# A change to a kernel

A Trainium2 kernel in raw Bass. Each change is traced through the code before it is run; then its result is given, and at the end why.

## The inputs

From the reference program:

~~~python
D_MODEL = 2048
BATCH = 1
SEQ = 128
DEPTH = 2
DEC_BATCH = 1
DEC_SEQ = 256
PAST_LEN = 128
GRID_W = 64
HEAD_DIM = 128
A_Q_HEADS = 8
A_KV_HEADS = 2
B_HEADS = 8
A_WIDTH = A_Q_HEADS * HEAD_DIM
A_KV_WIDTH = A_KV_HEADS * HEAD_DIM
B_WIDTH = B_HEADS * HEAD_DIM
L0_WIDTH = A_WIDTH + B_WIDTH
L0_IN = A_WIDTH + 2 * A_KV_WIDTH + 3 * B_WIDTH + L0_WIDTH
NA_WIN_H = 8
NA_WIN_W = 16
MLA_HEADS = 16
Q_LORA = 512
KV_LORA = 512
QK_NOPE = 128
QK_ROPE = 64
V_DIM = 128
L1_WIDTH = MLA_HEADS * V_DIM
L1_IN = Q_LORA + KV_LORA + QK_ROPE + L1_WIDTH
Q_BLOCK = 128
ROPE_THETA = 10000.0
EPS = 1e-6
NEG_INF = -1e30
kernel_name = 'hybrid_diffusion_prefix_step'
_drawn_inputs = setup_inputs
def setup_inputs(seed: int = 0) -> dict:
    key = jax.random.key(seed)
    ks = jax.random.split(key, 28)
    f32 = jnp.float32
    def nrm(k, shape, scale=1.0):
        return jax.random.normal(k, shape, f32) * scale
    def gain(k, n):
        return 1.0 + 0.05 * jax.random.normal(k, (n,), f32)
    D = D_MODEL
    return {
        'x_prompt': nrm(ks[0], (BATCH, SEQ, D)),
        'x_sample': nrm(ks[1], (DEC_BATCH, DEC_SEQ, D)),
        'cache_l0_a_k': nrm(ks[2], (DEC_BATCH, PAST_LEN, A_KV_HEADS, HEAD_DIM)),
        'cache_l0_a_v': nrm(ks[3], (DEC_BATCH, PAST_LEN, A_KV_HEADS, HEAD_DIM)),
        'cache_l0_b_k': nrm(ks[4], (DEC_BATCH, PAST_LEN, B_HEADS, HEAD_DIM)),
        'cache_l0_b_v': nrm(ks[5], (DEC_BATCH, PAST_LEN, B_HEADS, HEAD_DIM)),
        'cache_l1_ckv': nrm(ks[6], (DEC_BATCH, PAST_LEN, KV_LORA)),
        'cache_l1_krope': nrm(ks[7], (DEC_BATCH, PAST_LEN, QK_ROPE)),
        'c': nrm(ks[8], (DEC_BATCH, D)),
        'c_ctx': nrm(ks[9], (D,)),
        'l0_norm': gain(ks[10], D),
        'l0_ada_w': nrm(ks[11], (D, 3 * D), 0.5 * D ** -0.5),
        'l0_ada_b': nrm(ks[12], (3 * D,), 0.02),
        'l0_w_in': nrm(ks[13], (D, L0_IN), D ** -0.5),
        'l0_q_norm': gain(ks[14], HEAD_DIM),
        'l0_k_norm': gain(ks[15], HEAD_DIM),
        'l0_rpb': nrm(ks[16], (B_HEADS, 2 * NA_WIN_H - 1, 2 * NA_WIN_W - 1), 0.2),
        'l0_w_out': nrm(ks[17], (L0_WIDTH, D), L0_WIDTH ** -0.5),
        'l1_norm': gain(ks[18], D),
        'l1_ada_w': nrm(ks[19], (D, 3 * D), 0.5 * D ** -0.5),
        'l1_ada_b': nrm(ks[20], (3 * D,), 0.02),
        'l1_w_in': nrm(ks[21], (D, L1_IN), D ** -0.5),
        'l1_q_a_norm': gain(ks[22], Q_LORA),
        'l1_w_q_b': nrm(ks[23], (Q_LORA, MLA_HEADS * (QK_NOPE + QK_ROPE)), Q_LORA ** -0.5),
        'l1_kv_a_norm': gain(ks[24], KV_LORA),
        'l1_w_kv_b': nrm(ks[25], (KV_LORA, MLA_HEADS * (QK_NOPE + V_DIM)), KV_LORA ** -0.5),
        'l1_w_out': nrm(ks[26], (L1_WIDTH, D), L1_WIDTH ** -0.5),
        'final_norm': gain(ks[27], D),
    }
def setup_inputs(seed=0):
    import zlib
    import numpy as np
    out = dict(_drawn_inputs(seed))
    spreads = {}
    factors = {'cache_l0_a_k': 8.0,
     'cache_l0_a_v': 8.0,
     'cache_l0_b_k': 38.88,
     'cache_l0_b_v': 32.144,
     'cache_l1_ckv': 5.829,
     'cache_l1_krope': 8.0,
     'l0_q_norm': 8.0,
     'l0_rpb': 64.0,
     'l1_q_a_norm': 8.0,
     'l1_w_q_b': 2.676}
    for name, (base, spread) in spreads.items():
        noise = np.random.default_rng([zlib.crc32(name.encode()), seed]).standard_normal(out[name].shape)
        drawn = base * np.exp(spread * noise) if base else spread * noise
        out[name] = __import__('jax').numpy.asarray(drawn.astype(out[name].dtype))
    for name, factor in factors.items():
        out[name] = (out[name] * factor).astype(out[name].dtype)
    return out
~~~

## The kernel

This version passes the check below. Parts that the changes do not touch are left out, as marked.

~~~python
from contextlib import ExitStack
import numpy as np
import concourse.bass as bass
from concourse import mybir
F32 = mybir.dt.float32
F32R = mybir.dt.float32r
ALU = mybir.AluOpType
ACT = mybir.ActivationFunctionType
X = mybir.AxisListType.X
P = 128
D = 2048
KT = D // P
CH = 512
NT = 3
# ... lines 15 to 17 left out
GRID_W = 64
# ... lines 19 to 24 left out
SLOT = 1024
SPC = KT * CH // SLOT
KPS = SLOT // CH
RAW_RING, HI_RING, ADA_RING = 6, 3, 7
ADA_PAIRS = 5
# ... lines 30 to 36 stand in the diff
SC0 = HEAD ** -0.5
SC1 = (HEAD + ROPE) ** -0.5
GROUP = 4
LATENT = TOK - P
UNITS = GROUP * NT
# ... lines 42 to 44 left out
N_A, N_B, N_OUT, N_GATE, N_H = 2, 2, D // CH, D // CH, 4
EARLY = 12
LAST = 3
Y_CUT = D // 2
W_KV = 0
W_QA = W_KV + SPC
W_A = W_QA + SPC
W_B = W_A + N_A * 2 * SPC
W_O0 = W_B + (N_B * 4 - 1) * SPC
# ... lines 54 to 96 left out
RES_0, ROWS_0 = 1, 1
# ... lines 98 to 108 left out
def need(eng, sem, count):
    if count > 0:
        eng.wait_ge(sem, count)
# ... lines 112 to 118 left out
        self.before = Pair(index - 1) if index > 0 else None
# ... lines 120 to 131 left out
def build(nc, t_in, t_out):
    ctx = ExitStack()
    with ctx:
# ... lines 135 to 192 left out
        rows = sb("rows", [P, 6, CH])
# ... lines 194 to 226 left out
        gathered = sb("gathered", [P, 8])
        column = sb("column", [P, 33])
# ... lines 229 to 237 stand in the diff
        ada_flat = ada.rearrange("p r n -> p (r n)")
        ada_pair = [ada_flat[:, 2 * q * SLOT:2 * (q + 1) * SLOT] for q in range(3)]
# ... lines 240 to 247 left out
        AD = bank("ada_bank")
        S = [bank("scores0"), bank("scores1")]
        TB = bank("turned")
        OB = bank("attended")
        BX = [S[0], S[1], TB, OB]
        PAIR_BANKS = G + [AD]
        QB = [S[0], S[1], OB]
# ... lines 255 to 263 left out
        v_in = [sem(f"v_in{i}") for i in range(V_RING)]; v_used = sem("v_used")
        gv_in = [sem(f"gv_in{i}") for i in range(V_RING)]; gv_used = sem("gv_used")
        column_set = sem("column_set"); summed = sem("summed")
        rows_free = sem("rows_free")
# ... lines 268 to 271 left out
        evac = sem("evac")
# ... lines 273 to 281 left out
        gate_done = sem("gate_done")
# ... lines 283 to 292 left out
        o_made = sem("o_made"); o_gated = sem("o_gated"); o_hi = sem("o_hi"); o_low = sem("o_low")
        grow_out = sem("grow_out"); gbc_in = sem("gbc_in"); res_in = sem("res_in")
        res_done = sem("res_done"); x1_out = sem("x1_out"); x1_last = [sem(f"x1_last{t}") for t in range(NT)]; y_left = sem("y_left"); y_right = sem("y_right"); gained = sem("gained")
        y_out = sem("y_out"); fn_in = sem("fn_in"); lc_in = sem("lc_in"); gain_in = sem("gain_in")
        x1_dram = nc.dram_tensor("x1_scratch", [P, NT, D], F32, kind="Internal").ap()
# ... lines 298 to 316 stand in the diff
        sums_at += [W_O0 + j for j in sorted(sums_in_out)]
        V_END = len(SUMS) * KT
# ... lines 319 to 336 left out
        def stack(head):
            if head < 2 * N_H:
# ... lines 339 to 353 left out
        def _(sp):
# ... lines 355 to 369 left out
            for e in range(1, SLICES):
                for half in range(2):
                    load_w(2 * e - 2 + half)
                    for q in range(2):
                        load_ada(SPC // 2 * e + 2 * half + q)
            load_w(W_A - 2)
            load_w(W_A - 1)
# ... lines 377 to 382 left out
            def load_spare():
                for n, place in enumerate(spare):
                    sp.dma_start(place, t_in["ada_all"][3 * HALVES + n]
# ... lines 386 to 393 stand in the diff
                at = 3 * HALVES + 2 * (KT - V_GATE + v % V_GATE) + v // V_GATE
                sp.dma_start(gate_ring[:, v % V_RING, :], t_in["ada_all"][at]).then_inc(gv_in[v % V_RING], 16)
            for w in range(W_A, W_A + 2):
                load_w(w)
            sp.wait_ge(ada_used, 2 * HALVES)
            in_order = list(visits)
            load_visit(visits[in_order[0]])
            for v in range(V_RING):
                load_sum(v)
            for w in range(W_A + 2, W_END):
                load_w(w)
                slot = w - RAW_RING
                if slot in in_order[:-1]:
                    load_visit(visits[in_order[in_order.index(slot) + 1]])
                for v in range(V_RING, V_END):
                    if sums_at[v - V_RING] == slot:
                        load_sum(v)
                if slot == W_O0 + 2 * SPC:
                    sp.wait_ge(o_done, N_UH)
                    load_spare()
                if slot == W_QL + LAST:
# ... lines 415 to 419 left out
            for t in range(NT):
# ... lines 421 to 425 left out
                sp.dma_start(out[:, Y_CUT:D], u[:, t, Y_CUT:D]).then_inc(y_out, 16)
            sp.wait_ge(y_out, 96)
        @block.tensor
        def _(pe):
# ... lines 430 to 512 left out
            def ada_visit(slot):
                if slot not in visits:
                    return
                q = visits[slot]
                if q == 0:
                    need(pe, rows_free, ROWS_0)
                    need(pe, slice_copied, SLICES)
                for i in range(VISIT):
                    k, half = 2 * q + i // 2, i % 2
                    p = VISIT * q + i
                    landed(pe, p_in, p)
                    for gg in range(2):
# ... lines 525 to 536 stand in the diff
                if k == SHARED - 1:
                    last.then_inc(spare_used, 1)
            def add_partitions(bank_, half, sums):
                for gg in range(2):
                    g = 2 * half + gg
                    for v in range(2):
# ... lines 543 to 555 stand in the diff
                pe.wait_ge(x_free, X_QN)
                for half in range(2):
                    last = add_partitions(S[0], half, [[gate_acc[:, half, v, gg * CH:(gg + 1) * CH]
                                                        for gg in range(2)] for v in range(2)])
                last.then_inc(summed, 1)
            def ada_slice(e, visits):
                for v in visits:
                    if v == 0:
                        need(pe, slice_copied, e)
                    for half in range(2):
                        at = SPC * e + 2 * v + half
                        landed(pe, ada_in, at // 2)
                        slot = ada_pair[at // 2 % ADA_PAIRS][:, at % 2 * SLOT:(at % 2 + 1) * SLOT]
                        for kk in range(KPS):
                            k = 4 * v + 2 * half + kk
                            g = k % 4
                            last = pe.matmul(AD[32 * g:32 * g + 32, :], silu_c[:, k, :],
                                             slot[:, kk * CH:(kk + 1) * CH],
                                             start=(v == 0), stop=(v == 3), tile_position=(0, 32 * g))
                        last.then_inc(ada_used, 1)
            def gather_slice(e):
                need(pe, slice_copied, e + 1)
                need(pe, t_free, T_M + e)
                turn(TB, [rows[:, e % 2, b * P:(b + 1) * P] for b in range(4)]).then_inc(t_done, 1)
            def turn_tokens(k):
                if k >= len(QB):
                    before = k - len(QB)
# ... lines 583 to 608 left out
            def gate_slot(i, j):
# ... lines 610 to 612 left out
                for b in range(GROUP):
                    if j == 0:
                        pe.wait_ge(evac, M_G + i * GROUP + b - 3)
# ... lines 616 to 675 left out
            def first_chunks(e, c, tiles=range(NT)):
                if e == 0 and c == 1:
                    for half in range(2):
                        pe.wait_ge(x0_free[half], KT // 2)
# ... lines 680 to 695 left out
            for i in range(N_A):
# ... lines 697 to 717 left out
                for n in range(UNITS):
                    prob_turn(n0 + n, n % NT, tau + (1 + GROUP + n))
                    if n + 2 < UNITS:
# ... lines 721 to 725 left out
                    for piece in (2 * n, 2 * n + 1):
                        j = piece // NT
                        chunk_slot((W_A + SPC + j + i * (2 * SPC)), j, m + NT, tiles=[piece % NT])
                    for j in beside(n):
                        ada_visit(W_A + SPC + j + i * (2 * SPC))
                attend_a(UNITS - 1)
            for i in range(N_B):
                w0, m = W_B + i * 4 * SPC, (M_B + i * 4 * NT)
                tau, n0 = (T_B + i * T_B_PER), (N_UB + i * UNITS)
                for j in range(3 * SPC):
                    if j == 3 * SPC - 1:
                        need(pe, t_free, tau + 2 * GROUP)
                        if i == N_B - 1:
                            pe.wait_ge(x_free, X_U0 + EARLY)
# ... lines 740 to 747 stand in the diff
                        need(pe, evac, m)
                        turn_in(tau + h, token_blocks(stage[0], h * P))
                    if SPC + 1 <= j < SPC + 5:
                        h = j - SPC - 1
                        need(pe, evac, m + NT)
# ... lines 753 to 755 left out
                    if i == N_B - 1 and early_u0(j):
# ... lines 757 to 765 left out
                for n in range(UNITS):
                    prob_turn(n0 + n, n % NT, tau + (2 * GROUP + n))
                    if n + 2 < UNITS:
# ... lines 769 to 771 left out
                    if i == N_B - 1:
# ... lines 773 to 777 left out
                attend_b(UNITS - 1)
            finish_turned_chunk(X_U0, W_O0, M_O0, UNITS // NT, N_UH, T_H)
            for i in range(N_OUT - 1):
# ... lines 781 to 789 stand in the diff
            first_latent_chunk()
# ... lines 791 to 797 stand in the diff
                if k > 0:
                    pe.matmul(*low, start=False, stop=False)
                last = pe.matmul(AD[:, 0:TOK], kr_pair[:, k].rearrange("p s n -> p (s n)"), act_hi[:, k, :],
# ... lines 801 to 804 left out
            for i in range(N_GATE - 1):
                for j in range(SPC):
                    gate_slot(i, j)
                    if i == 0 and j == 0:
                        pe.wait_ge(evac, M_KR + 1)
# ... lines 810 to 816 stand in the diff
            for j in range(SPC):
                gate_slot(N_GATE - 1, j)
# ... lines 819 to 825 left out
            def rope_chunk(c):
# ... lines 827 to 829 left out
                for j in range(R_SLOTS):
# ... lines 831 to 833 left out
                    for t in range(NT):
                        if j == 0:
                            pe.wait_ge(evac, m + t + 1 - 4)
                        rows_t = slice(t * P, (t + 1) * P)
# ... lines 838 to 846 left out
            def turn_rope(index):
                c = index // 4
                pe.wait_ge(evac, M_R + (c + 1) * NT)
# ... lines 850 to 853 left out
            def pair_product(g, c):
# ... lines 855 to 860 left out
                pe.wait_ge(evac, g.m + c + 1 - 4)
# ... lines 862 to 929 left out
            def pair_attention(g, following):
                for t in range(NT):
# ... lines 932 to 940 left out
                    if following is None:
                        if t == 0:
                            pe.wait_ge(pair_low, PAIR_PRODUCTS * 2 * N_H - 1)
# ... lines 944 to 955 left out
                    if following is None:
                        if t == 0:
                            pe.wait_ge(pair_low, PAIR_PRODUCTS * 2 * N_H)
# ... lines 959 to 983 left out
        def _(act):
# ... lines 985 to 1019 left out
            def evacuate(m, w, outs, scale=1.0, banks=G):
                for t, out in enumerate(outs):
                    tile_done(m, w, t)
                    copy(out, banks[t][:], scale).then_inc(evac, 1)
            def evacuate_gate(m, w, col, tiles=range(NT), banks=G):
                for t in tiles:
                    tile_done(m, w, t)
                    copy(u[:, t, col:col + CH], banks[t][:], 0.5)
                    act.activation(stage[1][:, t, :], banks[t][:], ACT.Tanh, scale=0.5).then_inc(evac, 1)
# ... lines 1029 to 1047 left out
            def square_sums(rows_, sizes, at, width, before):
                for t, tile in enumerate(sizes):
                    if before + t > 0:
                        act.wait_ge(ss_ready, before + t)
# ... lines 1052 to 1061 left out
            def copy_slice(e):
                act.wait_ge(ada_used, SPC * (e + 1))
                need(act, t_done, T_M + e - 1)
                copy(rows[:, e % 2, :], AD[:]).then_inc(slice_copied, 1)
# ... lines 1066 to 1090 left out
            act.wait_ge(evac, NT)
# ... lines 1092 to 1095 left out
            for i in range(N_A):
                m, tau, n0 = (M_A + i * (2 * NT)), (T_A + i * T_A_PER), (N_UA + i * UNITS)
                for j in range(SPC):
# ... lines 1099 to 1106 left out
                    if j == 1:
# ... lines 1108 to 1111 left out
                        copy(k_group, v4[:, :, slice(i * HEAD, i * HEAD + HEAD)]).then_inc(group_copied, 1)
# ... lines 1113 to 1139 left out
            for i in range(N_B):
                m, tau = (M_B + i * 4 * NT), (T_B + i * T_B_PER)
                n0 = (N_UB + i * UNITS)
                for j in range(3 * SPC):
# ... lines 1144 to 1161 left out
                    if i == N_B - 1:
                        for k in early_u0(j):
                            turned_high(X_U0 + k, act_hi[:, k, :], TOK)
# ... lines 1165 to 1171 stand in the diff
                        evacuate_gate(m + (2 * NT), w_gate, i * CH + N_A * CH, [0, 1])
                    prob_copy(n0 + n, n % NT, tau + (2 * GROUP + n))
                    if n + 2 < UNITS:
                        exponent(n0 + (n + 2), (n + 2) % NT, NEAR)
                    if n == 0:
                        evacuate_gate(m + (2 * NT), w_gate, i * CH + N_A * CH, [2])
                    for j in beside(n) if i < N_B - 1 else []:
# ... lines 1179 to 1182 left out
                    if i == N_B - 1 and n % NT == 1:
                        split_hi(W_O0 + 2 + n // NT)
            def chunk_squares(i, res, sums, tiles=range(NT)):
                cols = slice(i * CH, i * CH + CH)
                for t in tiles:
                    need(act, res_done, res + t + 1)
                    need(act, ss_ready, sums + t)
                    act.activation(prob[:, 0:2, :].rearrange("p a n -> p (a n)")[:, 0:CH], u[:, t, cols],
                                   ACT.Square, accum_out=ss[:, slice(i * NT + t, i * NT + t + 1)])\
# ... lines 1192 to 1218 left out
            act.wait_ge(v_used, V_END)
# ... lines 1220 to 1237 left out
            for c in range(2):
                for j in range(4 if c == 0 else 0, SPC):
                    if j == SPC - 1 and c == 0:
                        evacuate(M_QL, (W_QL + j), [stage[0][:, t, :] for t in range(NT)])
                    if j == SPC - 1 and c == 1:
                        act.wait_ge(vb_out, N_B * 16)
                        evacuate((M_QL + NT), (W_QL + SPC + j), [v4[:, kt, :] for kt in KEY_TILE])
                    split_hi(W_QL + c * SPC + j + 2)
            for t in range(NT):
                act.wait_ge(evac, M_QL + 1 + t)
# ... lines 1248 to 1250 left out
            copy(krot, AD[:, 0:TOK]).then_inc(evac, 1)
            split_hi(W_G + 1)
            for t in range(NT):
                act.wait_ge(evac, M_QL + NT + 1 + t)
                act.wait_ge(ss_ready, SS_LAT - 2 * NT + 1 + t)
                act.activation(stage[1][:, t, :], v4[:, KEY_TILE[t], :], ACT.Square,
                               accum_out=ss[:, NT + t:NT + t + 1]).then_inc(ss_ready, 1)
            for i in range(N_GATE):
# ... lines 1259 to 1265 stand in the diff
                            turned_high(X_CKV + j - 4, ckv_hi[:, j - 4, :], KEYS)
                    split_hi(W_G + i * SPC + j + 2)
                act.wait_ge(gate_done, (N_A + N_B) * NT + i * GROUP)
# ... lines 1269 to 1271 left out
                for b in range(GROUP):
# ... lines 1273 to 1279 left out
                    act.activation(gate_tanh[:, b, :], PAIR_BANKS[b][:, 0:TOK], ACT.Tanh, scale=0.5)\
                        .then_inc(evac, 1)
            turned_high(X_KR, kr_hi[:], KEYS)
            act.wait_ge(gate_done, (N_A + N_B) * NT + N_GATE * GROUP)
# ... lines 1284 to 1290 left out
            def rope_high(index):
                act.wait_ge(x_done, X_R + (index if index < 6 else 7) + 1)
                for h in range(2):
                    high, _, half = stack_halves(index, h)
                    copy(high, bank_of(X_R + index)[half, 0:TOK]).then_inc(rope_hi, 1)
            def pair_out(g, c):
# ... lines 1297 to 1303 left out
                if c < 2:
                    copy(qT[:, h + c, 0:P], bank_[:, 0:P], SC1)
                    copy(q_hi[:, h + c, P:TOK], bank_[:, P:TOK], SC1).then_inc(evac, 1)
                elif c < 4:
                    copy(kT[:, h + c - 2, 0:P], bank_[:, 0:P])
                    copy(k_hi[:, h + c - 2, P:KEYS], bank_[:, P:KEYS]).then_inc(evac, 1)
                elif c == 4:
                    copy(v4[:, 0, h * P:(h + 2) * P], bank_[:, 0:2 * P])
                    copy(v_hi[:, 1, h * P:(h + 2) * P], bank_[:, 2 * P:4 * P]).then_inc(evac, 1)
                else:
                    copy(v_hi[:, 2:4, h * P:(h + 2) * P],
                         bank_[:].rearrange("p (t d) -> p t d", t=2)).then_inc(evac, 1)
# ... lines 1316 to 1326 left out
            def turned_p_high(g, n):
                if n < 4:
                    need(act, o_made, 4 * (g.index - 1) + 3 + n % 2)
                if g.index == N_H and n == 2:
                    act.wait_ge(o_low, 2 * N_H)
# ... lines 1332 to 1337 left out
            def pair_attention(g, following):
                for t in range(NT):
# ... lines 1340 to 1346 left out
                    after, m = (g, n + 2) if t < NT - 1 else (following, 0)
# ... lines 1348 to 1378 left out
            def scale_left(t):
                act.wait_ge(rstd_ready, POW_Y + t + 1)
                act.wait_ge(gained, (N_OUT - 1) * NT)
                part = u[:, t, 0:Y_CUT]
                copy(part, part, rstd[:, t:t + 1]).then_inc(y_left, 1)
# ... lines 1384 to 1394 left out
        def _(dve):
# ... lines 1396 to 1434 left out
            def modulation(first, third, gain):
                for which in range(2):
                    x = first + which
                    dve.wait_ge(x_done, x + 1)
                    for v in range(2):
                        part = BX[x % 4][:].rearrange("p (j g q) -> p q g j", j=4, g=4)[:, v]
# ... lines 1441 to 1453 left out
            def modulation_slice(e):
                need(dve, t_done, T_M + e + 1)
                at = slice(KPS * e, KPS * (e + 1))
# ... lines 1457 to 1466 left out
            def add_rows(third_at, used, count):
                dve.wait_ge(used, count)
                dve.wait_ge(rows_in, 8 * 16)
                rows_at = rows[:, third_at, :]
                dve.tensor_tensor(rows_at, AD[:], rows_at, ALU.add).then_inc(rows_free, 1)
            def add_sums(third_at, part, bank_, count):
# ... lines 1473 to 1480 stand in the diff
                    return dve.tensor_scalar(out, slot, scalar, None, ALU.mult)
# ... lines 1482 to 1498 stand in the diff
                half, k = at // V_GATE, at % V_GATE
                landed(dve, gv_in, at)
                need(dve, gv_used, at)
                for v in range(2):
                    acc = gate_acc[:, half, v, :]
                    last = add_product(acc, gate_ring[:, at % V_RING, :], KT - V_GATE + k, v,
# ... lines 1505 to 1517 left out
            def token_sum(t, squares):
# ... lines 1519 to 1522 left out
                dve.tensor_scalar(ms[:, t:t + 1], total, 1.0 / D, EPS, ALU.mult, ALU.add).then_inc(ms_ready, 1)
            def last_residual(t, m, w_end):
# ... lines 1525 to 1528 left out
                dve.tensor_tensor(stage[0][:, t, :], G[t][:], gate_bc[:, min(t, 1), D - CH:D], ALU.mult)\
                    .then_inc(evac, 1)
                dve.wait_ge(evac, m + t + 1)
# ... lines 1532 to 1592 left out
            def finish_gate(m, gates, col, tiles=range(NT)):
                for t in tiles:
                    need(dve, evac, m + t + 1)
                    at = u[:, t, col:col + CH]
                    dve.scalar_tensor_tensor(out=at, in0=stage[1][:, t, :], scalar=1.0, in1=at,
                                             op0=ALU.add, op1=ALU.mult).then_inc(gate_done, 1)
                need(dve, gate_done, gates + tiles[-1] + 1)
            def finish_turned_gate(i):
                for b in range(GROUP):
                    at = gated[:, i * GROUP + b, :]
                    dve.wait_ge(evac, M_G + i * GROUP + b + 1)
                    dve.scalar_tensor_tensor(out=at, in0=gate_tanh[:, b, :], scalar=1.0, in1=at,
                                             op0=ALU.add, op1=ALU.mult).then_inc(gate_done, 1)
                dve.wait_ge(gate_done, (N_A + N_B) * NT + (i + 1) * GROUP)
# ... lines 1607 to 1612 left out
            def finish_turned_chunk(x, xh, w, first):
                split_lo(w + first + 2)
                for k in range(EARLY, KT):
# ... lines 1616 to 1621 stand in the diff
                own.add(dve.tensor_scalar(gain_q[:], gain_q[:], SC0, None, ALU.mult))
                for t in range(NT):
# ... lines 1624 to 1681 left out
            for half in range(2):
                dve.wait_ge(x0_free[half], KT // 2)
# ... lines 1684 to 1694 left out
            for i in range(N_A):
                m, tau, n0 = (M_A + i * (2 * NT)), (T_A + i * T_A_PER), (N_UA + i * UNITS)
                for j in range(SPC):
# ... lines 1698 to 1733 left out
                    if j in sums_in_a:
                        for v in range(2):
                            part_product(i * SPC + sums_in_a[j], v)
                for n in range(UNITS):
                    if n + 2 < UNITS:
# ... lines 1739 to 1743 left out
                    for j in beside(n):
                        split_lo(W_A + SPC + j + 2 + i * (2 * SPC))
                    part_product(i * SPC + 2 + n // 2, n % 2)
                output(n0 + (UNITS - 1), NT - 1, i * CH + (GROUP - 1) * P)
                if i == 0:
                    add_rows(2, p_used, P_END)
            for i in range(N_B):
                m, tau = (M_B + i * 4 * NT), (T_B + i * T_B_PER)
                n0, col = (N_UB + i * UNITS), (N_A + i) * CH
                if i == 0:
                    dve.wait_ge(o_done, n0)
# ... lines 1755 to 1762 stand in the diff
                        maximum(n0 + 1, 1, 0, True)
                    split_lo(W_B + i * 4 * SPC + j + 2)
                    if j in sums_in_b[i]:
                        for v in range(2):
                            part_product(sums_in_b[i][j], v)
                    if i == N_B - 1:
                        for k in early_u0(j):
                            low_block(X_U0, XH_U0, k)
                for n in range(UNITS):
                    if n + 2 < UNITS:
                        maximum(n0 + (n + 2), (n + 2) % NT, (n + 2) // NT, True)
                    if 1 <= n <= NT:
                        finish_gate(m + (2 * NT), ((N_A + i) * NT), col, [n - 1])
                    if n > 0:
                        output(n0 + (n - 1), (n - 1) % NT, col + (n - 1) // NT * P)
                    for j in beside(n) if i < N_B - 1 else []:
                        split_lo(W_B + (i * 4 + 3) * SPC + j + 2)
                    if i == 0 and n in sums_in_units:
                        part_product(sums_in_units[n], n % 2)
                    if i == N_B - 1 and n % NT == 2:
# ... lines 1783 to 1789 stand in the diff
            dve.wait_ge(res_in, 32)
            residual(0)
            for i in range(1, N_OUT - 1):
                for j in range(SPC):
                    split_lo(W_O0 + i * SPC + j + 2)
                    if SPC * i + j in sums_in_out:
                        for v in range(2):
                            part_product(sums_in_out[SPC * i + j], v)
                dve.wait_ge(evac, M_O0 + (i + 1) * NT)
                dve.wait_ge(res_in, 32 * (i + 1))
                residual(i * CH)
# ... lines 1801 to 1807 stand in the diff
            def trunk_sum(t):
                token_sum(t, SS_OUT0 + (N_OUT - 1) * NT)
# ... lines 1810 to 1814 left out
            first, rest = slice(0, D - CH), slice(D - CH, D)
# ... lines 1816 to 1889 left out
            for i in range(N_GATE - 1):
                for j in range(3 if i == 0 else 0, SPC):
# ... lines 1892 to 1898 stand in the diff
                if j < 4:
                    turned_low(X_QN + j, qn_hi[:, j, :], qn_lo[:, j, :], TOK, XH_QN + j)
# ... lines 1901 to 1905 left out
            def rope_low(index):
                for h in range(2):
                    high, low, half = stack_halves(index, h)
                    dve.wait_ge(rope_hi, 2 * index + h + 1)
                    last = dve.tensor_tensor(low, bank_of(X_R + index)[half, 0:TOK], high.bitcast(F32),
                                             ALU.subtract)
                last.then_inc(x_free, 1)
            for c in range(2):
                split_lo(W_R + c * R_SLOTS + 2)
                for t in range(1, NT):
                    dve.wait_ge(evac, M_R + c * NT + t + 1)
# ... lines 1917 to 1924 left out
            def pair_lower(g, c):
                at, bank_ = 2 * g.parity + c % 2, pair_bank(g.index, c)
                dve.wait_ge(evac, g.m + c + 1)
# ... lines 1928 to 1942 left out
            def scale(g, n):
                at = g.n + n
                part = prob[:, at % 3, 0:P if n < 2 else 3 * P]
# ... lines 1946 to 1948 left out
                dve.tensor_scalar(part, part, rinv[:, at % 4:at % 4 + 1], None, ALU.mult).then_inc(p_scaled, 1)
# ... lines 1950 to 1963 left out
            def out_low(g, h):
                head = 2 * g.index + h
                dve.wait_ge(o_hi, head + 1)
                dve.tensor_tensor(act_lo[:, head, :], gated[:, head, :], act_hi[:, head, :].bitcast(F32),
                                  ALU.subtract).then_inc(o_low, 1)
            def pair_attention(g, following):
                for t in range(NT):
# ... lines 1971 to 1991 left out
                    after, m = (g, n + 2) if t < NT - 1 else (following, 0)
# ... lines 1993 to 2030 left out
            dve.wait_ge(evac, M_O1 + NT)
# ... lines 2032 to 2054 left out
            def scale_middle(t):
                dve.wait_ge(rstd_ready, POW_Y + t + 1)
                part = u[:, t, Y_CUT:D - CH]
                dve.tensor_scalar(part, part, rstd[:, t:t + 1], None, ALU.mult).then_inc(y_right, 1)
            def scale_last(t):
                part = u[:, t, D - CH:D]
                dve.scalar_tensor_tensor(out=part, in0=part, scalar=rstd[:, t:t + 1], in1=fnorm[:, D - CH:D],
                                         op0=ALU.mult, op1=ALU.mult).then_inc(y_right, 1)
            for i in range(1, N_OUT - 1):
# ... lines 2064 to 2068 left out
                dve.wait_ge(evac, M_O1 + (i + 1) * NT)
# ... lines 2070 to 2092 left out
        def _(pool):
            def power(at, width):
                need(pool, ms_ready, at + 1)
                part = slice(0, width)
                pool.tensor_tensor(rstd[:, part], ms[:, part], mhalf[:, part], ALU.pow).then_inc(rstd_ready, 1)
# ... lines 2098 to 2105 left out
            pool.memset(rows[:, 2:6, :], 0.0).then_inc(rows_zero, 1)
# ... lines 2107 to 2127 left out
            for g in range(4):
# ... lines 2129 to 2131 left out
                pool.dma_start(rows[group, 3:6, :], bass.AP(b1.tensor, b1.offset + g * CH,
                                                            [[0, 2], [D, 3], [1, CH]])).then_inc(rows_in, 16)
# ... lines 2134 to 2141 left out
            for i in range(N_B):
                m, n0 = (M_B + i * 4 * NT), (N_UB + i * UNITS)
# ... lines 2144 to 2149 left out
                pool.dma_start(kcache[:], kc[:, slice(i * CH, i * CH + CH)]).then_inc(kc_in, 16)
                pool.dma_start(v4[:, 1, :], vc[:, slice(i * CH, i * CH + CH)]).then_inc(vc_in, 16)
# ... lines 2152 to 2156 left out
                    .then_inc(bias_ready, 1)
                need(pool, evac, m + NT)
# ... lines 2159 to 2166 stand in the diff
                pool.wait_ge(grow_out, 32 * (layer + 1))
# ... lines 2168 to 2174 stand in the diff
                pool.dma_start(stage[1][:, 0, :], t_in["x_prompt"][0][:, cols]).then_inc(res_in, 16)
                pool.dma_start(stage[1][:, 1:3, :],
# ... lines 2177 to 2187 left out
            pool.wait_ge(vb_out, N_B * 16)
            pool.dma_start(v4[:, 1, :], t_in["cache_l1_ckv"][0]).then_inc(lc_in, 16)
            pool.dma_start(krows[:, 1, 0, :], t_in["cache_l1_krope"][0]).then_inc(lc_in, 16)
            power(POW_LAT, 2 * NT)
# ... lines 2192 to 2198 stand in the diff
                pool.dma_start(stage[1], x1_dram[:, :, slice(i * CH, i * CH + CH)]).then_inc(res_in, 16)
            for t in range(NT):
                token_power(POW_Y, t)
            pool.wait_ge(side_out, 64)
            pool.wait_ge(kb_out, N_B * 16)
            pool.wait_ge(vb_out, N_B * 16)
# ... lines 2205 to 2208 left out
SS_OUT0 = (1 + 1 + N_A) * NT
SS_LAT = SS_OUT0 + N_OUT * NT + 2 * NT
def token_order():
    column, row = np.meshgrid(np.arange(GRID_W), np.arange(4), indexing="ij")
    token = row * GRID_W + column
    return np.concatenate([token[GRID_W // 2 - 1::-1].reshape(-1), token[GRID_W // 2:].reshape(-1)])
def slots(w, columns):
    out = []
    for c in columns:
        part = w[:, c:c + CH].reshape(KT // KPS, KPS, P, CH)
        out.append(part.transpose(0, 2, 1, 3).reshape(KT // KPS, P, SLOT))
    return out
def lay_out(x):
# ... lines 2222 to 2248 left out
    rows = np.stack([f["l0_ada_w"], f["l1_ada_w"]]).reshape(2, KT, P, 3, 2, SLOT)\
# ... lines 2250 to 2302 left out
~~~

## The check

Each version is built for the chip and then run in the instruction-level simulator with its race detector on. The run must end, and the outputs must be finite and agree with the reference within bounds. A version can fail by a data race, a semaphore race, a deadlock, NaN or inf, wrong values, a read of memory that it has not written, or a refusal by the build. The simulator fills memory that was never written with NaN and refuses most reads of bytes that still belong to an earlier tile.

## Change 1, to the kernel above

~~~diff
--- before.py
+++ after.py
@@ -30,7 +30,8 @@
 V_RING, P_RING = 3, 4
 SHARED = 2
 V_GATE = KT - SHARED
-SUMS = [(4, 0), (4, 1), (3, 0), (3, 1)]
+SUMS = [(4, 0), None, (4, 1), (3, 0), (3, 1)]
+VISITED = KT // 2
 SLICES = KT // KPS
 HALVES = 2 * KT
 EPS = 1e-6
@@ -229,9 +230,10 @@
         late_acc = sb("late_acc", [P, 2, CH], F32, at=late_at)
         bias_acc = sb("bias_acc", [P, 2, 2, CH], F32, at=bias_at)
         halves = ada.rearrange("p r (g n) -> p r g n", g=2)
-        early_of = [[rows[:, 0:2, :], u[:, 0:2, D - CH:D]], [halves[:, 0], halves[:, 1]],
-                    [halves[:, 2], halves[:, 3]], [halves[:, 2], halves[:, 3]]]
-        sums_of = early_of[:2] + [[rows[:, 0:2, :], late_acc[:]], [bias_acc[:, 0], bias_acc[:, 1]]]
+        gate_of = [[halves[:, 0], halves[:, 1]], [halves[:, 2], halves[:, 3]]]
+        scale_of = [[rows[:, 0:2, :], u[:, 0:2, D - CH:D]], [halves[:, 0], halves[:, 1]]]
+        early_shift = [halves[:, 2], halves[:, 3]]
+        shift_of = [[rows[:, 0:2, :], late_acc[:]], [bias_acc[:, 0], bias_acc[:, 1]]]
         spare_k = sb("spare_k", [P, 2, 2, CH], F32, at=kT_at)
         spare_q = sb("spare_q", [P, 2, CH], F32, at=qT_at)
         spare = [spare_k[:, 0], spare_k[:, 1], spare_q[:], v4[:, 2:4, :]]
@@ -298,19 +300,16 @@
         gate_dram = nc.dram_tensor("gate_scratch", [2, 2, D], F32, kind="Internal").ap()
         block = ctx.enter_context(nc.Block())
         VISIT = 4
-        visits = {W_A + 2 * q + 1: q for q in range(SPC)}
-        P_END = 2 * KT
+        visits = {W_A + 2 * q + 1: q for q in range(VISITED // 2)}
+        P_END = 2 * VISITED
         sums_in_a = {5: 0, 6: 1}
-        sums_in_b = [{j: KT + n for n, j in enumerate(j for j in range(2, 23) if j % 4 != 1)},
-                     {j: 2 * KT + 4 + n
-                      for n, j in enumerate((2, 3, 4, 5, 6, 7, 8, 9, 11, 13, 15, 16, 18, 19, 20, 22))}]
-        sums_in_units = {n: 2 * KT + (n - 2) // 2 for n in range(2, 10)}
-        sums_in_out = {SPC * i + j: 3 * KT + 4 + 6 * (i - 1) + n
-                       for i, places in ((1, (0, 1, 2, 4, 5, 6)), (2, (0, 1, 2, 4, 5)))
-                       for n, j in enumerate(places)}
-        sums_in_out = {at: v + 1 for at, v in sums_in_out.items()}
-        sums_in_out[UNITS // NT] = 3 * KT + 4
-        V_MOVED = [None, None, 3 * KT - 2, 3 * KT + 4]
+        sums_in_b = [{j: KT + n for n, j in enumerate(j for j in range(23) if j != 16)},
+                     {j: 2 * KT + 10 + n for n, j in enumerate(j for j in range(23) if j != 20)}]
+        sums_in_units = {n: 2 * KT + 6 + (n - 2) // 2 for n in range(2, 10)}
+        out_places = [SPC * i + j for i, places in ((0, range(UNITS // NT, SPC)), (1, (0, 1, 2, 4, 5, 6)),
+                                                    (2, (0, 1, 2, 4, 5, 6))) for j in places]
+        sums_in_out = {at: 4 * KT + n for n, at in enumerate(out_places)}
+        V_MOVED = 4 * KT - 2
         sums_at = [W_A + i * 2 * SPC + j for i in range(N_A) for j in (5, 6, 8, 9, 11, 12, 13, 15)]
         sums_at += [W_B + j for j in sums_in_b[0]] + [W_B + 3 * SPC + j for j in (2, 3, 5, 6)]
         sums_at += [W_B + 4 * SPC + j for j in sums_in_b[1]]
@@ -386,8 +385,12 @@
                                  .rearrange("p (g n) -> p g n", g=2)).then_inc(spare_in, 16)
             def load_sum(v):
                 need(sp, v_used, v + 1 - V_RING)
-                third, half = SUMS[v // KT]
-                at = (third - 2) * HALVES + 2 * (v % KT) + half
+                if SUMS[v // KT] is None:
+                    half, k = divmod(v % KT, KT - VISITED)
+                    at = 2 * (VISITED + k) + half
+                else:
+                    third, half = SUMS[v // KT]
+                    at = (third - 2) * HALVES + 2 * (v % KT) + half
                 sp.dma_start(v_ring[:, v % V_RING, :], t_in["ada_all"][at]).then_inc(v_in[v % V_RING], 16)
             def load_gate_sum(v):
                 need(sp, gv_used, v + 1 - V_RING)
@@ -525,12 +528,12 @@
                         g = 2 * half + gg
                         last = pe.matmul(AD[32 * g:32 * g + 32, :], silu_c[:, k, :],
                                          p_ring[:, p % P_RING, gg * CH:(gg + 1) * CH], start=(k == 0),
-                                         stop=(k == KT - 1), tile_position=(0, 32 * g))
+                                         stop=(k == VISITED - 1), tile_position=(0, 32 * g))
                     last.then_inc(p_used, 1)
             def spare_row(k):
                 pe.wait_ge(spare_in, 2 * SHARED * 16)
                 if k == 0:
-                    pe.wait_ge(rows_free, ROWS_0 + 3)
+                    pe.wait_ge(rows_free, ROWS_0 + 4)
                 for g in range(4):
                     last = pe.matmul(AD[32 * g:32 * g + 32, :], silu_c[:, k, :], spare[2 * k + g // 2][:, g % 2],
                                      start=(k == 0), stop=(k == SHARED - 1), tile_position=(0, 32 * g))
@@ -543,13 +546,12 @@
                         last = pe.matmul(bank_[32 * g:32 * g + 32, :], column[:, 1 - v:33 - v], sums[v][gg],
                                          start=(v == 0), stop=(v == 1), tile_position=(0, 32 * g))
                 return last
-            def third_sums(n):
+            def row_sums(sums_of, used, free):
                 pe.wait_ge(column_set, 1)
-                pe.wait_ge(v_used, 2 * KT * (n + 1))
-                need(pe, rows_free, ROWS_0 + 1 + n)
+                pe.wait_ge(v_used, used)
+                pe.wait_ge(rows_free, free)
                 for half in range(2):
-                    last = add_partitions(AD, half, [[a[:, gg, :] for gg in range(2)]
-                                                     for a in sums_of[2 * n + half]])
+                    last = add_partitions(AD, half, [[a[:, gg, :] for gg in range(2)] for a in sums_of[half]])
                 last.then_inc(summed, 1)
             def gate_sums():
                 pe.wait_ge(gv_used, 2 * V_GATE)
@@ -740,8 +742,12 @@
                         near_score(n0, 0, 0)
                         near_score(n0 + 1, 0, 1)
                     chunk_slot((w0 + j), j % SPC, m + (NT * (j // SPC)))
-                    if i == 1 and j == 0:
-                        third_sums(0)
+                    if i == 0 and j == 16:
+                        pe.wait_ge(evac, m)
+                        row_sums(gate_of, 2 * KT, ROWS_0 + 1)
+                    if i == 1 and j == 6:
+                        pe.wait_ge(evac, m)
+                        row_sums(scale_of, 3 * KT, ROWS_0 + 2)
                     ada_visit(w0 + j)
                     if 1 <= j < 5:
                         h = j - 1
@@ -781,9 +787,9 @@
                 for j in range(SPC if i < N_OUT - 2 else SPC - LAST):
                     chunk_slot((W_O0 + SPC + j + i * SPC), j, (M_O0 + NT + i * NT))
                     if i == N_OUT - 2 and j == 0:
-                        third_sums(1)
+                        row_sums(shift_of, 5 * KT, ROWS_0 + 3)
                     if i == N_OUT - 2 and j == 2:
-                        pe.wait_ge(rows_free, ROWS_0 + 3)
+                        pe.wait_ge(rows_free, ROWS_0 + 4)
                         for which in range(2):
                             turn_out((X_MOD1 + which), [rows[:, 3 + which, b * P:(b + 1) * P] for b in range(4)])
             last_slots(W_QL, {SPC - 3: [0], SPC - 2: [1]})
@@ -791,7 +797,7 @@
             for j in range(SPC):
                 chunk_slot((W_QL + SPC + j), j, (M_QL + NT))
             w = W_KR
-            pe.wait_ge(rows_free, ROWS_0 + 4)
+            pe.wait_ge(rows_free, ROWS_0 + 5)
             need(pe, lo_ready, w + 1)
             for k in range(KT):
                 low = (AD[0:ROPE, 0:TOK], kr_pair[:, k, 0], act_lo[:, k, :])
@@ -810,7 +816,7 @@
                         turn_out(X_KROW, [krot[:, t * P:(t + 1) * P] for t in range(NT)])
                     if i == N_GATE - 2 and j == 6:
                         gate_sums()
-            pe.wait_ge(rows_free, ROWS_0 + 5)
+            pe.wait_ge(rows_free, ROWS_0 + 6)
             pe.wait_ge(qn_ready, N_A * NT + NT)
             pe.wait_ge(kvn_ready, 2)
             pe.wait_ge(lc_in, 32)
@@ -1165,7 +1171,7 @@
                 act.wait_ge(kb_out, 16 * (i + 1))
                 need(act, t_done, tau + 2 * GROUP)
                 if i == N_B - 1:
-                    act.wait_ge(rows_free, ROWS_0 + 2)
+                    act.wait_ge(rows_free, ROWS_0 + 3)
                 w_gate = w
                 for n in range(UNITS):
                     if n == 0:
@@ -1259,7 +1265,7 @@
                 for j in range(SPC if i < N_GATE - 1 else SPC - 1):
                     if i == N_GATE - 1:
                         if j == 0:
-                            act.wait_ge(rows_free, ROWS_0 + 5)
+                            act.wait_ge(rows_free, ROWS_0 + 6)
                         if j < 4:
                             turned_high(X_QN + j, qn_hi[:, j, :], TOK)
                         else:
@@ -1473,8 +1479,6 @@
                 dve.wait_ge(summed, count)
                 rows_at = rows[part, third_at, :]
                 dve.tensor_tensor(rows_at, bank_[part, :], rows_at, ALU.add).then_inc(rows_free, 1)
-            def add_third(n):
-                add_sums(SUMS[2 * n][0], slice(None), AD, n + 1)
             def add_product(out, slot, k, v, before):
                 scalar = silu_c[:, k, v:v + 1]
                 if before is None:
@@ -1482,17 +1486,25 @@
                 return dve.scalar_tensor_tensor(out=out, in0=slot, scalar=scalar, in1=before,
                                                 op0=ALU.mult, op1=ALU.add)
             def part_product(at, v):
-                part, k = at // KT, at % KT
+                part, k, row = at // KT, at % KT, at % KT
                 slot = v_ring[:, at % V_RING, :].rearrange("p (g n) -> p g n", g=2)
-                moved = V_MOVED[part]
-                out = sums_of[part][v] if moved is None or at >= moved else early_of[part][v]
-                before = early_of[part][v] if moved is None or at <= moved else out
+                if part == 1:
+                    half, k = divmod(k, KT - VISITED)
+                    row = VISITED + k
+                    before = out = gate_of[half][v]
+                elif part in (0, 2):
+                    before = out = scale_of[part // 2][v]
+                elif part == 3:
+                    out = early_shift[v] if at < V_MOVED else shift_of[0][v]
+                    before = early_shift[v] if at <= V_MOVED else out
+                else:
+                    before = out = shift_of[1][v]
                 if v == 0:
                     landed(dve, v_in, at)
                     need(dve, v_used, at)
-                    if at == V_MOVED[2]:
+                    if at == V_MOVED:
                         need(dve, t_done, T_B + T_B_PER + 2 * GROUP)
-                last = add_product(out, slot, k, v, None if k == 0 else before)
+                last = add_product(out, slot, row, v, None if k == 0 else before)
                 if v == 1:
                     last.then_inc(v_used, 1)
             def gate_product(at):
@@ -1616,6 +1628,8 @@
                     low_block(x, xh, k)
                 for j in range(first + 1, SPC):
                     split_lo(w + j + 2)
+                    for v in range(2):
+                        part_product(sums_in_out[j], v)
             def key_norms():
                 dve.wait_ge(ss_ready, 2 * NT)
                 dve.wait_ge(const_in, CONSTS * 16)
@@ -1755,8 +1769,10 @@
                     own.add(dve.memset(prob[:, :, NEAR:3 * P], 0.0))
                     own.sync()
                 for j in range(3 * SPC):
-                    if i == 1 and j == 1:
-                        add_third(0)
+                    if i == 0 and j == 17:
+                        add_sums(2, slice(None), AD, 1)
+                    if i == 1 and j == 8:
+                        add_sums(4, slice(None), AD, 2)
                     if j == 3 * SPC - 1:
                         dve.wait_ge(bias_ready, i + 1)
                         maximum(n0, 0, 0, True)
@@ -1783,7 +1799,7 @@
                         split_lo(W_O0 + 2 + n // NT)
                 output(n0 + (UNITS - 1), NT - 1, col + (GROUP - 1) * P)
             for v in range(2):
-                part_product(V_MOVED[3], v)
+                part_product(sums_in_out[UNITS // NT], v)
             finish_turned_chunk(X_U0, XH_U0, W_O0, UNITS // NT)
             dve.wait_ge(evac, M_O0 + NT)
             dve.wait_ge(gbc_in, 32)
@@ -1801,7 +1817,7 @@
             for j in range(SPC - 2):
                 split_lo(W_QL - SPC + j + 2)
                 if j == 1:
-                    add_third(1)
+                    add_sums(3, slice(None), AD, 3)
                 if j == 3:
                     modulation(X_MOD1, 3, 3)
             dve.wait_ge(res_in, 32 * N_OUT)
@@ -1892,7 +1908,7 @@
                     split_lo(W_G + j + 2 + i * SPC)
                     gate_products(W_G + j + i * SPC)
                     if i == N_GATE - 2 and j == 7:
-                        add_sums(5, slice(None), S[0], 3)
+                        add_sums(5, slice(None), S[0], 4)
                 finish_turned_gate(i)
             done = N_GATE - 1
             for j in range(SPC):
@@ -2159,8 +2175,8 @@
                 pool.dma_start(kb[:, slice(i * CH, i * CH + CH)], stage[1][:, 0, :]).then_inc(kb_out, 16)
                 need(pool, evac, m + 2 * NT)
                 pool.dma_start(vb[:, slice(i * CH, i * CH + CH)], v4[:, 0, :]).then_inc(vb_out, 16)
-            def gate_rows(layer, third, after):
-                pool.wait_ge(rows_free, ROWS_0 + 1 + 4 * layer)
+            def gate_rows(layer, third, free, after):
+                pool.wait_ge(rows_free, free)
                 for v in range(2):
                     pool.dma_start(gate_dram[layer, v].rearrange("(g n) -> g n", g=4),
                                    rows[v:v + 97:32, third, :]).then_inc(grow_out, 16)
@@ -2168,7 +2184,7 @@
                 pool.wait_ge(*after)
                 for v in range(2):
                     to_all(gate_bc[:, v, :], gate_dram[layer, v], gbc_in)
-            gate_rows(0, 2, (v_used, V_MOVED[3] + 1))
+            gate_rows(0, 2, ROWS_0 + 3, (v_used, V_MOVED + 1))
             for i in range(N_OUT):
                 need(pool, res_done, (RES_0 + i * NT))
                 cols = slice(i * CH, i * CH + CH)
@@ -2192,7 +2208,7 @@
             pool.wait_ge(kvn_ready, 2)
             pool.dma_start(t_out["ckv"][0], v4[:, 0, :]).then_inc(side_out, 16)
             pool.dma_start(t_out["krope"][0], krows[:, 0, 0, :]).then_inc(side_out, 16)
-            gate_rows(1, 5, (o_low, 2 * 2 * N_H))
+            gate_rows(1, 5, ROWS_0 + 6, (o_low, 2 * 2 * N_H))
             to_all(fnorm[:], t_in["final_norm"], fn_in)
             for i in range(N_OUT):
                 need(pool, res_done, (RES_0 + (N_OUT + i) * NT))
~~~

### Trace

1. The hunks in order.
- Constants: `SUMS` gets five parts and `VISITED` = 8.
- Buffers: `early_of`/`sums_of` become `gate_of`, `scale_of`, `early_shift`, `shift_of` over `halves` 0..3, `rows`, `u`, `late_acc`, `bias_acc`.
- Schedule tables: `visits`, `P_END` = 16, `sums_in_*`, `V_MOVED` = 62.
- SP: `load_sum` gets a branch for the `None` part.
- PE: the stop flag, `row_sums` with its places, and later `rows_free` counts.
- ACT: two `rows_free` counts rise by one.
- DVE: `part_product`, products in `finish_turned_chunk`, `add_sums` places, and `summed` 4 for the last.
- Pool: `gate_rows` waits on `ROWS_0 + 3` and on `v_used` 63. Before, these were `ROWS_0 + 1` and 53.

2. Visits. q = 0..3 at W_A+1, 3, 5, 7 gives p = 0..15 and k = 0..7, and `stop` falls at k = 7. `add_rows(2, p_used, P_END)` waits for 16. The SP chain `in_order[:-1]` ends with the fourth visit. This agrees.

3. Is every product computed exactly once? A gives 0..15. B0 gives 16..31 at j = 0..15 and 32..37 at j = 17..22. Units n = 2..9 give 38..41, both v. B1 gives 42..61 at j = 0..19, then 62 and 63 at j = 21, 22. `out_places` is 4..7, 8, 9, 10, 12, 13, 14, 16, 17, 18, 20, 21, 22, giving 64..79. Product 64 is the separate call, and 65..67 are in `finish_turned_chunk`. `sums_at` has 16+22+4+22+16 = 80 entries, equal to `V_END`.

4. Do loads and scalars match? At 16, `divmod(0, 8)` gives half 0 and row 8; the load takes index 16. At 24, half 1 starts with `None`, row 8, index 17. At 31 both sides use row 15. The gate row is therefore k 0..7 through the visits plus 8..15 through the sums.

5. Is an accumulator overwritten too soon? `halves` 0 and 1 hold gate half 0, and product 32 overwrites them at B0 j = 17. DVE first runs `add_sums(2, ..., 1)`, which waits for the PE's `summed`. `halves` 2 and 3 are overwritten at product 48, in B1. `rows[:, 0:2]` is rewritten at product 62, after `add_sums(4, ..., 2)` at j = 8. At 62 `before` is `early_shift` and `out` is `shift_of[0]`; at 63 both are the latter. Closed by those waits.

6. Does the `rows_free` chain count right? `add_rows` gives 2, the gate sums 3, scale 4, shift 5, spare 6, last gate 7. The PE waits are 2, 3, 4, then 5 for the spare and turns, 6 for KR, and 7 after `gate_sums`. ACT waits for 4 before the gate evacuation reaches `u` columns 1536..2047, which the scale sums used. `summed` goes 1, 2, 3, 4. Each write of AD that waits for `rows_free` 2 to 6 follows the DVE read that raised the count it awaits.

7. Can the loads deadlock? At B0 j = 16 the PE waits for `v_used` 32, raised at DVE j = 15, whose splits reach slot 17. At B1 j = 6 it waits for 48, raised at j = 5. At W_O0+24 it waits for 80, raised at W_O0+22. Product 79 is loaded when slot W_O0+18 is retired, at w = W_O0+24. Product 67 is loaded at slot W_O0+4, before DVE needs it at 7. No cycle appears.

8. What did the Pool wait `pool.wait_ge(*after)` order? The old value was `V_MOVED[3] + 1` = 53. Product 52 ran in `for v in range(2): part_product(V_MOVED[3], v)`, after the entire last unit loop. That loop contains `finish_gate(..., [n - 1])` for n = 1..3, which reads `stage[1][:, t, :]` and ends with a wait on `gate_done`. So 53 also meant that `stage[1]` had been read for the last gate. The new value is 63, raised by product 62 at B1 j = 21, before any unit of that group.

9. Does the new wait still protect the four rows of `ada`, if `gate_bc` lies there? `rows_free` 4 covers `halves` 0 and 1, and 63 covers the last read of `halves` 2 and 3. The address of `gate_bc` is left out, but the waits fit that use.

10. What follows on Pool? Two `to_all` DMAs are issued, then `need(pool, res_done, (RES_0 + i * NT))`, which for i = 0 asks for 1. Then `pool.dma_start(stage[1][:, 0, :], t_in["x_prompt"]...)` and the DMA into `stage[1][:, 1:3, :]` are issued. Between them stand no `gate_done`, `evac` or `kb_out` wait.

11. Can `res_done` 1 replace the lost order? The last readers of `stage[1]` in this phase are the DVE `finish_gate` calls, whose increments go to `gate_done`. The printed DVE unit loop, `finish_turned_chunk` and the lines up to `residual(0)` contain no increment of `res_done`. The line that raises the first count is left out. A base count like `ROWS_0`'s most likely comes from early work, in which case it is already met. A hidden helper could still hold it.

12. Trace of the conflict with an early count. ACT waits for `rows_free` 4 and `kb_out` 32, then in units n = 0 runs `act.activation(stage[1][:, t, :], ..., ACT.Tanh)` for tiles 0, 1, 2 after chunk slots j = 16..23. DVE reads them at n = 1..3. Pool passes 63 once DVE ends product 62 at j = 21, and its residual DMAs may write `stage[1]` before, during or after those accesses. The Pool waits of its own B loop, `evac` at m + 2 * NT, are met before the gate evacuation. Nothing printed orders the two. The Trainium skill's DMA page says that two DMAs through the same engine are not ordered, and that the ordering a kernel author has is the completion semaphore. The `kb` DMA reading `stage[1][:, 0, :]` loses its transitive order through ACT's `kb_out` wait as well.

13. Weighing. Sums, counts and ring order agree. The fault found is the earlier release of Pool, which lets the residual load into `stage[1]` run beside the last gate's write and read. It rests partly on the unseen first increment of `res_done`. The forecast is a data race on `stage[1]`; wrong values would be only its consequence.

Verdict before the run: it fails with a data race (chance of passing: 33 in 100).

### Result

The version failed with a data race.

~~~text
RaceCondition: Single-core race (core 0)
WRITE(st_69) without proper synchronization with prior op WRITE(st_69) that updates res_in to 16, but this WRITE only waited on res_in >= 0. The prior op is SDMA packets on SWDGE queue 0 (qPoolDynamic) engines 0,1,2,3,4,5,6,7,8,9,10,11,12,13,14,15 (#33 on engine 0).
Prior Instruction I-13468 :  PL DMACopy wait:S[res_done]>=1 out=[dt.float32@st_69_set+1536:[[3072, 128], [1, 512]]] in=[dt.float32@in_x_prompt_set:[[2048, 128], [1, 512]]] queue=qPoolDynamic mode=Copy oob_is_err=True cce_op=AluOpType.bypass single_packet=False ant_dge_precooked=False  update:S[res_in]+=16
Current Instruction I-9430 : ACT Activation out=[dt.float32@st_69_set+1536:[[3072, 128], [1, 512]]] in=[dt.float32@gemm0_set:[[512, 128], [1, 512]], 0, 0.5, 0] func=ActivationFunctionType.Tanh  update:S[evac]++1
~~~

## Trying a fix

Steps 8 and 10 to 12 found this: Pool's I-13468, past `res_done` 1, and ACT's Tanh I-9430 both write `st_69`, `stage[1]`. The `gate_rows` count 63 set it off. A repair needs a count raised after the last unit loop: product 64's, 65, as 53 was.

~~~diff
--- before.py
+++ after.py
@@ -2185,5 +2185,5 @@
                 for v in range(2):
                     to_all(gate_bc[:, v, :], gate_dram[layer, v], gbc_in)
-            gate_rows(0, 2, ROWS_0 + 3, (v_used, V_MOVED + 1))
+            gate_rows(0, 2, ROWS_0 + 3, (v_used, sums_in_out[UNITS // NT] + 1))
             for i in range(N_OUT):
                 need(pool, res_done, (RES_0 + i * NT))
~~~

Product 64 follows the last `finish_gate` and its `gate_done` wait, so `v_used` 65 places the Tanh writes and their reads before Pool's residual DMAs. It also covers 63, so `ada` stays protected. Product 64 needs no `gbc_in` or `res_in`, and its load hangs on products from B1, so no cycle shows. The remaining risk is a second fault hidden by the first, in the new places of `row_sums` or in left-out lines. Chance of passing: 85 in 100.

The patched version passed the check.

The pass confirms that `v_used` 65 orders the last gate's use of `stage[1]` before the residual loads. It is a cure, though the patched version was not run on a chip. It gives up part of the earlier release: the two `to_all` loads of `gate_bc` again wait until the last unit loop has ended. The same wait placed between `gate_rows` and the residual loads would spare them that; no run tested it. Nor does a repair need a count raised after the last unit loop, as the try says: `gate_done` 12, which the last `finish_gate` raises at n = 3, would order the same Tanh writes and reads before the residual loads.

## Why change 1 failed

The message reports two writes of the same bytes that no wait orders. Before the change, the product count that released Pool came after the last `finish_gate`, so it ordered both the Tanh write and its read. A chip could be harmed too: by the Trainium skill's DMA page the DMA engines do not wait on semaphores, so on the load's side only a wait on Pool, which issues it, can hold it back, and here residual rows could replace tanh values, or the reverse. That is not run.

The trace in hindsight. The forecast of the trace was right and by the true cause. Steps 8 and 10 decided it and hold. Step 11 left open where `res_done` first rises; the message does not show the line, but settles that count 1 can come before the Tanh, since the load passed its wait ahead of it. Step 9 left the hidden address of `gate_bc` open, and the verdict did not rest on it. The lost order of the `kb` DMA in step 12 is not named by the message; the patched version restores it, because product 64 follows `finish_gate`, whose `evac` wait follows ACT's `kb_out` wait. That lost order need not be a race by itself: both DMAs are issued from Pool, and within one ring a later packet's write comes after an earlier packet's read, though nothing orders packets on different engines. The fear of a second, hidden fault in the try's forecast did not come true in the check.

To carry over. When a change moves the work that raises a semaphore count, or changes the count that a wait asks for, list every waiter on that count and every buffer it released by implication, then check that the new count, or another wait, still comes after every access of each that must come first.
